# A change to a kernel

A Trainium2 kernel in raw Bass. Each change is traced through the code before it is run; then its result is given, and at the end why.

## The inputs

From the reference program:

~~~python
D_MODEL = 1024
BATCH = 1
SEQ = 256
DEPTH = 4
N_MIXERS = 3
N_SUBLAYERS = 3
N_MOD = 3
Q_BLOCK = 128
LN_EPS = 1e-5
RMS_EPS = 1e-6
DEEPNORM_ALPHA = (2.0 * DEPTH) ** 0.25
DEEPNORM_BETA = (8.0 * DEPTH) ** -0.25
FFN_HIDDEN = ((8 * D_MODEL // 3 + 255) // 256) * 256
FFN_RES_WEIGHT = 0.5
MLA_HEADS = D_MODEL // 128
MLA_Q_RANK = 3 * D_MODEL // 8
MLA_KV_RANK = D_MODEL // 4
MLA_NOPE_DIM = 128
MLA_ROPE_DIM = 64
MLA_V_DIM = 128
ROPE_THETA = 10000.0
DIFF_HEAD_DIM = 64
DIFF_HEADS = D_MODEL // (2 * DIFF_HEAD_DIM)
LAMBDA_STD = 0.1
SSM_INNER = 2 * D_MODEL
SSM_HEAD_DIM = 64
SSM_HEADS = SSM_INNER // SSM_HEAD_DIM
SSM_STATE = 128
SSM_GROUPS = 4
SSM_CONV = 4
SSM_CHUNK = 128
SSM_CONV_DIM = SSM_INNER + 2 * SSM_GROUPS * SSM_STATE
N_MLA_LAYERS = (DEPTH + 2) // 3
N_DIFF_LAYERS = (DEPTH + 1) // 3
N_SSM_LAYERS = DEPTH // 3
DEPTH_2 = 1
N_MEM = 256
GN_EPS = 1e-5
ATT_HEADS = 8
ATT_HEAD_DIM = 64
ATT_WIDTH = ATT_HEADS * ATT_HEAD_DIM
ROT_DIM = ATT_HEAD_DIM // 4
def setup_inputs(seed=0):
    out = dict(first_inputs(seed))
    for name, value in second_inputs(seed + 1).items():
        if name != "x":
            out[name + "_2"] = value
    return out
def setup_inputs(seed=0):
    import zlib
    import numpy as np
    out = dict(_drawn_inputs(seed))
    spreads = {}
    factors = {'mla_q_norm_g': 8.0,
     'mla_kv_norm_g': 8.0,
     'diff_lambda_q': 8.0,
     'diff_lambda_k': 8.0,
     'diff_subln_g': 8.0,
     'ssm_conv_b': 8.0,
     'ssm_d_skip': 8.0,
     'ssm_norm_g': 8.0,
     'ret_gn_g_2': 2.854}
    for name, (base, spread) in spreads.items():
        noise = np.random.default_rng([zlib.crc32(name.encode()), seed]).standard_normal(out[name].shape)
        drawn = base * np.exp(spread * noise) if base else spread * noise
        out[name] = __import__('jax').numpy.asarray(drawn.astype(out[name].dtype))
    for name, factor in factors.items():
        out[name] = (out[name] * factor).astype(out[name].dtype)
    return out
~~~

## The kernel

This version passes the check below. Parts that the changes do not touch are left out, as marked.

~~~python
import math
from contextlib import ExitStack
import numpy as np
import concourse.bass as bass
from concourse import mybir
F32 = mybir.dt.float32
F32R = mybir.dt.float32r
I32 = mybir.dt.int32
ACT = mybir.ActivationFunctionType
ALU = mybir.AluOpType
AX = mybir.AxisListType.X
ds = bass.ds
P = 128
D = 1024
DC = D // P
S = 256
ST = S // P
DEPTH = 4
SUB = 3
# ... lines 20 to 23 left out
ALPHA = (2.0 * DEPTH) ** 0.25
NEG = -1e30
HALF = 1024
SLOT = 2 * HALF
RAW = 4
# ... lines 29 to 37 left out
def constants():
# ... lines 39 to 45 left out
    low = np.where(i[None, :] <= i[:, None], 0.0, NEG)
# ... lines 47 to 64 left out
    first = list(c)
# ... lines 66 to 97 left out
        at, o = {}, 0
# ... lines 99 to 107 left out
LNG, LNB, MISC = 288, 384, 480
CONVW = MISC + NROWS
VCOLS = CONVW + 96
def column(name, at=0):
# ... lines 112 to 115 left out
        o += r
ATT = ("scores", "maxed", "exped", "probs", "turned", "turned_out", "mixed", "mixed_out")
# ... lines 118 to 131 stand in the diff
                fin_sq=4, fin_sum=4, fin_std=4, fin_n=4, fin_hi=4, fin_lo=4, **{k: 8 for k in ATT}),
    "mem": dict(mem_std=1, mem_n=1),
# ... lines 134 to 146 left out
    after = {}
# ... lines 148 to 152 left out
        self.kind, self.args = kind, args
        self.n = n
        self.lin = {}
# ... lines 156 to 158 left out
class Plan:
    def __init__(self, steps):
        self.steps, self.total = [], {}
        self.mods = SUB * DEPTH
        self.blocks, self.width = [], []
        self.used = []
        self.load_at = []
        self.slot = [0] * RAW
# ... lines 167 to 174 stand in the diff
                self.total[k] = self.total.get(k, 0) + v
            self.steps.append(st)
# ... lines 177 to 182 left out
    def block(self, loads, units):
        b = len(self.blocks)
        self.blocks.append(loads)
        self.width.append({"dt": DC * SSM_H, "q_up": QUP}.get(loads[0][0], SLOT))
        self.slot[b % RAW] += 16 * len(loads)
        self.load_at.append(self.slot[b % RAW])
        self.used.append((self.lin + units[0], self.lin + units[1]))
        self.lin += units[-1]
        return b
    def linear(self, st, name, loads, units=(1, 2), pairs=1):
# ... lines 193 to 197 left out
        st.lin[name] = g
        return g
    def project(self, st, w, k):
# ... lines 201 to 207 stand in the diff
        pass
    def cols(self, st, name, w, lo, hi):
# ... lines 210 to 219 left out
    def plan_hyb(self, st, w):
        for i, k in enumerate(("aqk", "av", "rqk", "rv", "rg")):
            lo, hi = (0, 1024, 1536, 2560, 3072)[i], (1024, 1536, 2560, 3072, 3584)[i]
# ... lines 223 to 240 left out
def walk(eng, g, turn, first=2, last=0):
    rounds = (g.n - first - last) // 4
    if rounds < 2:
        first, rounds = g.n, 0
    elif not last:
        first = g.n - 4 * rounds
    for i in range(first):
        turn(i, None)
    if rounds:
        with eng.Fori(0, rounds) as it:
            for i in range(first, first + 4):
                turn(i, it)
        for i in range(first + 4 * rounds, g.n):
            turn(i, None)
def program(nc, plan, A, out, first, second):
    steps = plan.steps
    NB = len(plan.blocks)
    ctx = ExitStack()
    with ctx:
        def sem(name):
            return ctx.enter_context(nc.semaphore(name))
# ... lines 262 to 264 left out
        def at(name, shape, offset, dt=F32):
            assert base <= offset and offset + 4 * int(np.prod(shape[1:])) <= base + 4 * 53200 - 64
            return nc.alloc_sbuf_tensor_at(name, shape, dt, offset=offset)
        def room(nbytes):
            o = top[0]
            top[0] += (nbytes + 31) // 32 * 32
            return o
# ... lines 272 to 276 left out
        H_hi, H_lo = at("H_hi", [P, DC, S], o_hh, F32R), at("H_lo", [P, DC, S], o_hl, F32R)
        ax = at("ax", [P, DC, S], room(4 * DC * S))
# ... lines 279 to 281 left out
        hf = at("hf", [P, DC, S], o_hf)
# ... lines 283 to 290 left out
        K1 = at("K1", [P, first[2]], room(4 * first[2]))
        V = at("V", [P, VCOLS], room(4 * VCOLS))
# ... lines 293 to 299 stand in the diff
        acc = at("acc", [P, 3, S], room(12 * S))
        pool_tick = at("pool_tick", [P, 16], room(64))
        sq = at("sq", [P, DC, S], o_s1 + 4 * DC * S)
# ... lines 303 to 342 left out
        ps = ctx.enter_context(nc.psum_tensor("ps", [P, 8, 512], F32))
        def kc(name, lo=0, hi=None):
            o, w = first[1][name]
            return K1[:, o + lo:o + (w if hi is None else hi)]
        def kc2(name, lo=0, hi=None):
            o, w = second[1][name]
            return K2[:, o + lo:o + (w if hi is None else hi)]
        ident, ones = kc("ident"), kc("ones")
# ... lines 351 to 358 stand in the diff
            return (6, 2)[h % 2]
        def mixed_bank(h):
            return (3, 7)[h % 2]
        def vcol(o, n=1):
            return V[:, o:o + n]
        w_loaded = [sem(f"w_loaded{i}") for i in range(RAW)]
        w_hi, w_lo = sem("w_hi"), sem("w_lo")
        products = sem("products")
# ... lines 367 to 371 left out
        dve_step, act_step, pool_step = sem("dve_step"), sem("act_step"), sem("pool_step")
# ... lines 373 to 398 left out
        block = ctx.enter_context(nc.Block())
# ... lines 400 to 478 left out
        def _(pool):
            n = min(plan.mods, SUB * DEPTH)
            if n > 1:
                pool.wait_ge(s["cond_ready"], 1)
                with pool.Fori(1, n) as sub:
                    pool.wait_ge(s["mod_sum"], sub * 2)
                    pool.wait_ge(s["ax_ready"], sub)
                    for k in range(DC):
                        for half in range(2):
# ... lines 488 to 491 left out
                            if k == 0:
                                for i, r in enumerate(pieces):
                                    first = nc.gpsimd.tensor_scalar(total[:, r], w[:, r], cond[:, 0:1], 1.0, ALU.mult, ALU.mult)
# ... lines 495 to 505 left out
        def _(act):
            step = [0]
            def link(ins):
                step[0] += 1
                ins.then_inc(act_step, 1)
                act.wait_ge(act_step, step[0])
            def copy(dst, src):
                return nc.scalar.activation(dst, src, ACT.Copy)
# ... lines 514 to 519 left out
            def ready_table(func):
                nc.scalar.activation(tiny[:, 20:21], kc("misc", 4, 5), func)
# ... lines 522 to 529 left out
            def attend(n, heads, scale, kind):
                maps = 2 if kind == "diff" else 1
                full = kind == "xatt"
                width = 512 if full else CW
                tiles = ((0, S), (S, 2 * S)) if full else ((0, P), (P, CW))
                def exps(h):
                    act.wait_ge(s["maxed"], n["maxed"] + h + 1)
                    for m in range(maps):
                        for t, (a, b) in enumerate(tiles):
                            src = ps[:, 4 + h % 2, a:b] if full else prob[:, h % 4, m * width + a:m * width + b]
                            i = nc.scalar.activation(prob[:, h % 4, m * width + a:m * width + b], src, ACT.Exp,
                                                     bias=stat[:, h % 4, 4 + 2 * m + t:5 + 2 * m + t], scale=scale,
# ... lines 542 to 561 left out
            def act_init(st, n):
# ... lines 563 to 576 left out
                nc.scalar.activation(cosm[:, :], ang[:, 1, :], ACT.Sin, bias=kc("misc", 3, 4), scale=-1.0).then_inc(s["rope_sin"], 1)
                convert(0)
# ... lines 579 to 597 stand in the diff
                    p = g.p + i
                    u = g.l + 2 * (i + 1)
                    act.wait_ge(products, u if it is None else 8 * it + u)
# ... lines 601 to 672 left out
            def fin_stats(n, i, scale, eps):
                act.wait_ge(s["fin_sum"], n["fin_sum"] + i + 1)
                nc.scalar.activation(z[:, 2 * i:2 * i + 2, :], ps[:, 4 + i, :].rearrange("p (c n) -> p c n", c=2), ACT.Sqrt,
                                     bias=kc("misc", eps, eps + 1), scale=scale).then_inc(s["fin_std"], 1)
# ... lines 677 to 729 left out
            def act_hyb(st, n):
                L = st.lin
# ... lines 732 to 753 left out
            def act_xatt(st, n):
                L = st.lin
# ... lines 756 to 763 left out
            def act_pre(st, n):
                parts = steps[steps.index(st) - 1].kind == "post"
                for q in range(4):
                    act.wait_ge(s["ax_ready"], n["ax_ready"] - (3 - q) * parts)
                    nc.scalar.activation(sq[:, 2 * q:2 * q + 2, :], ax[:, 2 * q:2 * q + 2, :], ACT.Square).then_inc(s["squared"], 1)
                ready_table(ACT.Sqrt)
                act.wait_ge(s["x_sum"], n["x_sum"] + 1)
                nc.scalar.activation(std[:, 0, :], ps[:, 5, 0:S], ACT.Sqrt, bias=kc("misc", 2, 3), scale=1.0 / D).then_inc(s["std"], 1)
# ... lines 772 to 782 stand in the diff
            def act_store(st, n):
                act.wait_ge(s["out_turned"], n["out_turned"] + 1)
                copy(x_out[:, :, :], ps[:, 4:8, :].rearrange("p (t b) n -> p t (b n)", t=ST)).then_inc(s["out_ready"], 1)
# ... lines 786 to 790 left out
        def _(dve):
            step = [0]
            def link(ins):
                step[0] += 1
                ins.then_inc(dve_step, 1)
                dve.wait_ge(dve_step, step[0])
            tt, ts, stt = nc.vector.tensor_tensor, nc.vector.tensor_scalar, nc.vector.scalar_tensor_tensor
            def convert(b, it=None):
                if b >= NB:
                    return
                dve.wait_ge(w_hi, b + 1 if it is None else 4 * it + b + 1)
                r = slice(0, plan.width[b])
                tt(wlo[b % RAW][:, r], raw[b % RAW][:, r], whi[b % RAW][:, r].bitcast(F32), ALU.subtract).then_inc(w_lo, 1)
            def coefficients(sub, n):
# ... lines 805 to 827 stand in the diff
                    dve.wait_ge(s[ready], n[ready] + q + 1)
                    link(tt(f, f if q > 1 else sq[:, 0:2, :], sq[:, 2 * q:2 * q + 2, :], ALU.add))
                tt(acc[:, 1, :], acc[:, 1, :], acc[:, 2, :], ALU.add).then_inc(s["folded"], 1)
# ... lines 831 to 841 stand in the diff
                    i = ts(hf[:, c, :], z[:, c, :], G1[:, c:c + 1], B1[:, c:c + 1], ALU.mult, ALU.add)
                    if c % 2:
                        i.then_inc(s["hf"], 1)
                for q in range(4):
# ... lines 846 to 852 stand in the diff
                    ring = len(mod_first)
                    dve.wait_ge(first_loaded[u % ring], 16 * (u // ring + 1))
                    w = mod_first[u % ring]
                    if k == 0:
                        ts(mod_acc[:, half, :], w, cond[:, 0:1], None, ALU.mult).then_inc(mod_used, 1)
# ... lines 858 to 878 left out
                nc.vector.tensor_reduce(tiny[:, 4:6], lamrow[:, 0:2, :], AX, ALU.add).then_inc(s["lam_sum"], 1)
                dve.wait_ge(s["lam_exp"], 1)
                link(tt(tiny[:, 2:3], tiny[:, 7:8], tiny[:, 6:7], ALU.subtract))
# ... lines 882 to 887 stand in the diff
                convert(1)
# ... lines 889 to 892 left out
                spread(n)
# ... lines 894 to 943 stand in the diff
                    p = g.p + 2 * j + 1
                    v = plan.free_val[p - 1]
                    dve.wait_ge(banks_free[(p - 1) % 2], v if it is None else 2 * it + v)
                    u = g.l + 4 * (j + 1)
                    dve.wait_ge(products, u if it is None else 8 * it + u)
                    tt(am[:, j % 2], sg[:, j % 2], ps[:, bank(p):bank(p) + 2, 0:S], ALU.mult).then_inc(banks_free[p % 2], 1)
                def product_lo(j, it=None):
                    v = n["a_hi"] + j + 1
                    dve.wait_ge(s["a_hi"], v if it is None else 2 * it + v)
                    r = slice(2 * j, 2 * j + 2) if it is None else ds(it * 4 + 2 * j, 2)
# ... lines 954 to 959 stand in the diff
                        product_lo(i // 2 - 1, it)
                walk(dve, g, turn)
# ... lines 962 to 966 left out
            def attend(n, heads, scale, kind):
                maps = 2 if kind == "diff" else 1
                full = kind == "xatt"
# ... lines 970 to 1031 left out
            def dve_mla(st, n):
# ... lines 1033 to 1045 left out
                def rotate(j):
# ... lines 1047 to 1050 left out
                    link(tt(rtmp[:, 1, 0, :], ps[:, 6 + j % 2, 0:S], sinm[:, :], ALU.mult))
                    tt(QRp[:, j, :], rtmp[:, 0, 0, :], rtmp[:, 1, 0, :], ALU.add).then_inc(s["qr_ready"], 1)
# ... lines 1053 to 1058 stand in the diff
                convert(kv.b + 1)
                latent_n(1, 2, 5)
# ... lines 1061 to 1073 left out
                    if j:
                        rotate(j - 1)
# ... lines 1076 to 1090 stand in the diff
                for i in range(4):
                    dve.wait_ge(s["fin_std"], n["fin_std"] + i + 1)
                    r = slice(2 * i, 2 * i + 2)
                    link(nc.vector.reciprocal(z[:, r, :], z[:, r, :]))
                    stt(O1[:, r, :], O1[:, r, :], tiny[:, 1:2], z[:, r, :], ALU.mult, ALU.mult).then_inc(s["fin_n"], 1)
                    if i:
                        fin_low(n, i - 1)
# ... lines 1098 to 1104 stand in the diff
                    p = g.p + j
                    dve.wait_ge(products, g.l + (j + 1) * g.upb)
# ... lines 1107 to 1177 left out
            def dve_hyb(st, n):
# ... lines 1179 to 1209 left out
                for i in range(4):
                    dve.wait_ge(s["fin_std"], n["fin_std"] + i + 1)
                    link(nc.vector.reciprocal(z[:, 2 * i:2 * i + 2, :], z[:, 2 * i:2 * i + 2, :]))
                    for c in range(2 * i, 2 * i + 2):
                        gain = vcol(column("attn_gn_g_2", c)) if i < 2 else vcol(column("ret_gn_g_2", c - 4))
# ... lines 1215 to 1276 left out
        def _(pe):
            def three(out, w, wo, wn, x_hi, x_lo, first, last, swap=False, rest=False):
                a, b = whi[w][:, wo:wo + wn] if isinstance(wn, int) else wn(whi[w]), None
                b = wlo[w][:, wo:wo + wn] if isinstance(wn, int) else wn(wlo[w])
                for i, (l, r) in enumerate(((a, x_hi), (a, x_lo), (b, x_hi))):
                    if swap:
                        l, r = r, l
                    m = pe.matmul(out, l, r, start=first and i == 0, stop=last and i == 2, skip_group_check=rest)
                return m
            def wait_banks(p, it=None):
                if plan.free_need[p] or it is not None:
                    v = plan.free_need[p]
                    pe.wait_ge(banks_free[p % 2], v if it is None else 2 * it + v)
# ... lines 1290 to 1325 stand in the diff
                            if h == 0 or per == 1:
                                v = count + k // per + 1
                                pe.wait_ge(ready, v if it is None else 4 * it + v)
                            wait_split(b, h, it)
                        if i == 0 and h == 0 and c == 4:
                            wait_banks(g.p + 1)
                        if it is None:
# ... lines 1333 to 1345 stand in the diff
            def pe_init(st, n):
                pe.wait_ge(c_loaded, 32)
                pe.transpose(ps[:, 3, 0:DC], crow[:, :], ident[0:DC, 0:DC]).then_inc(s["c_turned"], 1)
# ... lines 1349 to 1362 left out
                mod_sums(16, 24)
            def folded(n, signal):
# ... lines 1365 to 1384 stand in the diff
                def parts(h):
# ... lines 1386 to 1439 left out
            def pe_mla(st, n):
# ... lines 1441 to 1446 left out
                def rotate(j):
                    p = q.p + j
                    pe.wait_ge(banks_free[p % 2], plan.free_val[p])
                    if j >= 2:
                        pe.wait_ge(s["qr_ready"], n["qr_ready"] + j - 1)
# ... lines 1452 to 1458 stand in the diff
                for j in range(kv.n):
# ... lines 1460 to 1494 left out
                project(st, H_hi, H_lo, s["mixed_out"], n["mixed_out"], 1)
# ... lines 1496 to 1511 stand in the diff
                fin_sums(n)
# ... lines 1513 to 1519 stand in the diff
                wait_split(g.b, 0)
                for t in range(ST):
# ... lines 1522 to 1570 left out
                for i in range(4):
# ... lines 1572 to 1574 left out
                    for c in range(4):
                        m = pe.matmul(ps[:, 4 + i % 2, 0:S], ones, sqg[:, i % 2, c, :], start=c == 0, stop=c == 3)
                    m.then_inc(s["fin_sum"], 1)
# ... lines 1578 to 1584 stand in the diff
                row(L["rg"], H_hi, H_lo)
                read(L["rg"])
# ... lines 1587 to 1614 left out
                for i in range(2):
                    pe.matmul(ps[:, 4 + i, :], ones, O1[:, 4 + 2 * i:6 + 2 * i, :], start=True, stop=True).then_inc(s["fin_mean"], 1)
                pe.wait_ge(s["fin_cent"], n["fin_cent"] + 2)
                fin_sums(n, kc("half"))
                project(st, H_hi, H_lo, s["fin_lo"], n["fin_lo"], 2)
            def pe_mem(st, n):
# ... lines 1621 to 1628 stand in the diff
                            for t in range(ST):
                                m = pe.transpose(ps[:, 4 + c // 2, c % 2 * S + t * P:c % 2 * S + t * P + P], mem[:, t, c * P:c * P + P], ident)
# ... lines 1631 to 1656 left out
def schedule(A):
    def ffn(s):
# ... lines 1659 to 1676 left out
def kernel(**inputs):
# ... lines 1678 to 1681 left out
    for name in _INS:
        a = np.ascontiguousarray(inputs[name])
        arrays[f"in_{name}_dram"] = a
        A[name] = nc.dram_tensor(f"in_{name}_dram", a.shape, mybir.dt.from_np(a.dtype), kind="ExternalInput").ap()
    out = nc.dram_tensor("out_0_dram", (1, S, D), F32, kind="ExternalOutput").ap()
    (first, at1), (second, at2) = constants()
    plan = Plan(schedule(A))
    program(nc, plan, A, out, (nc.inline_tensor(first, name="constants_first").ap(), at1, first.shape[1]),
            (nc.inline_tensor(second, name="constants_second").ap(), at2, second.shape[1]))
    r = _run(nc, [arrays], core_ids=[0])
    return r.results[0]["out_0_dram"]
~~~

## The check

Each version is built for the chip and then run in the instruction-level simulator with its race detector on. The run must end, and the outputs must be finite and agree with the reference within bounds. A version can fail by a data race, a semaphore race, a deadlock, NaN or inf, wrong values, a read of memory that it has not written, or a refusal by the build. The simulator fills memory that was never written with NaN and refuses most reads of bytes that still belong to an earlier tile.

## Change 1, to the kernel above

~~~diff
--- before.py
+++ after.py
@@ -118,14 +118,14 @@
 SIGNALS = {
     "init": dict(c_turned=1, vec_turned=2, vec_ready=3, cond_ready=1, z_in=1, mod_sum=2, angle=1, rope_sin=2, lam_sum=1, lam_exp=1, hf=4, h_hi=4, h_lo=4, ax_ready=1),
     "ffn": dict(a_hi=FP, a_lo=FP),
-    "ln": dict(z_ready=8, zsum=7, folded=1, ln_sum=1, centred=4, squared=4, ln_var=1, std=1, mod_sum=2, hf=4, h_hi=4, h_lo=4, ax_ready=1),
+    "ln": dict(z_ready=8, zsum=7, squared=8, sqsum=7, ln_tok=1, ln_sum=1, ln_var=1, var=1, std=1, diag=1, rstd=1, centred=4, rstd_out=1, mod_sum=2, hf=8, h_hi=8, h_lo=8, ax_ready=1),
     "mla": dict(lat_sq=3, lat_sum=2, kr_rot=1, lat_std=2, lat_n=2, lat_hi=2, lat_lo=2, kr_ready=1, qr_rot=4, qr_ready=4, mixed_hi=MLA_H,
                 **{k: MLA_H for k in ATT}),
     "diff": dict(fin_sq=4, fin_sum=4, fin_std=4, fin_n=4, fin_hi=4, fin_lo=4, **{k: 8 for k in ATT}),
     "ssm": dict(conv_out=12, x_turned=8, x_out=8, dt_in=1, dt_ln=1, adt=1, acum=1, acum_t=1, cb=4, cb_out=4, spread=SSM_H,
                 dec=SSM_H, dec_exp=SSM_H, mixing=SSM_H, ssd=SSM_H, y_out=SSM_H // 2,
                 fin_sq=4, fin_sum=4, fin_std=4, fin_n=4, fin_hi=4, fin_lo=4),
-    "ln_last": dict(z_ready=8, zsum=7, folded=1, ln_sum=1, centred=4, squared=4, ln_var=1, std=1, ax_ready=1),
+    "ln_last": dict(z_ready=8, zsum=7, squared=8, sqsum=7, ln_tok=1, ln_sum=1, ln_var=1, var=1, std=1, diag=1, rstd=1, centred=4, ax_ready=1),
     "pre": dict(folded=1, squared=4, x_sum=1, std=1, hf=4, h_hi=4, h_lo=4),
     "post": dict(folded=1, y_sq=4, y_sum=1, std=1, ax_ready=4),
     "hyb": dict(rot=8, rot_out=8, kq=4, kq_out=4, ret=4, ret_out=4, fin_mean=2, fin_cent=2,
@@ -167,8 +167,11 @@
         self.lin = 0
         self.free_need, self.free_val = [], []
         self.free = [0, 0]
+        parts = 0
         for name, *args in steps:
             st = Step(name, args, {k: self.total.get(k, 0) for k in SEMS})
+            parts = SIGNALS[name].get("h_lo", parts)
+            st.parts = parts
             {"ffn": self.plan_ffn, "mla": self.plan_mla, "diff": self.plan_diff, "ssm": self.plan_ssm, "hyb": self.plan_hyb,
              "xatt": self.plan_xatt}.get(name, self.plan_none)(st, *args)
             for k, v in SIGNALS[name].items():
@@ -201,7 +204,7 @@
         n = k // 2
         g = Linear(n, len(self.blocks), self.lin, len(self.free_need), 2)
         for j in range(n):
-            self.block([("out", w, j)], (1, 2) if j < n - 1 else (DC, DC))
+            self.block([("out", w, j)], (1, 2) if j < n - 2 else (DC, DC) if j == n - 2 else (0, 0))
         self.pair(False), self.pair(False)
         st.lin["out"] = g
     def plan_none(self, st, *args):
@@ -293,7 +296,8 @@
         cond = at("cond", [P, DC], room(32))
         modc = at("modc", [P, 24], room(96))
         G1, B1, G2, B2, gw = (at(k, [P, DC], room(32)) for k in ("G1", "B1", "G2", "B2", "gw"))
-        t8 = at("t8", [P, 2, DC], room(64))
+        t8 = at("t8", [P, DC], room(32))
+        LNA = at("LNA", [P, 2, 96], room(768))
         std = at("std", [P, 2, S], room(8 * S))
         cosm, sinm = at("cosm", [P, S], room(4 * S)), at("sinm", [P, S], room(4 * S))
         tiny = at("tiny", [P, 64], room(256))
@@ -351,8 +355,12 @@
         def bank(p):
             return 2 * (p % 2)
         def ybank(g, c):
+            if c == DC - 1:
+                return ps[:, 6, 0:S]
             b = bank(g.p + c // 4) + c % 4 // 2
             return ps[:, b, c % 2 * S:(c % 2 + 1) * S]
+        def ready(g, c):
+            return g.l + 2 * (g.n - 2) + 1 + (c | 1 if c < DC - 2 else c)
         def score_bank(h, m=0, maps=1):
             return 4 + h % 2 if maps == 1 else 4 * (1 - h % 2) + m
         def turned_bank(h):
@@ -579,19 +587,20 @@
                 convert(1)
                 split_h(n)
             def act_ln(st, n):
-                for q in range(4):
-                    act.wait_ge(s["centred"], n["centred"] + q + 1)
-                    nc.scalar.activation(sq[:, 2 * q:2 * q + 2, :], z[:, 2 * q:2 * q + 2, :], ACT.Square).then_inc(s["squared"], 1)
                 ready_table(ACT.Sqrt)
-                act.wait_ge(s["ln_var"], n["ln_var"] + 1)
-                nc.scalar.activation(std[:, 0, :], ps[:, 5, 0:S], ACT.Sqrt, bias=kc("misc", 1, 2), scale=1.0 / D).then_inc(s["std"], 1)
+                for c in range(DC):
+                    act.wait_ge(s["z_ready"], n["z_ready"] + c + 1)
+                    nc.scalar.activation(sq[:, c, :], z[:, c, :], ACT.Square).then_inc(s["squared"], 1)
+                act.wait_ge(s["var"], n["var"] + 1)
+                nc.scalar.activation(tiny[:, 38:40], tiny[:, 36:38], ACT.Sqrt, bias=kc("misc", 1, 2)).then_inc(s["std"], 1)
                 if st.kind == "ln":
+                    if steps[steps.index(st) + 1].kind in ("ffn", "ssm"):
+                        ready_table(ACT.Silu)
                     for c in range(DC):
-                        if c % 2 == 0:
-                            act.wait_ge(s["hf"], n["hf"] + c // 2 + 1)
-                        i = nc.scalar.activation(H_hi[:, c, :], hf[:, c, :], ACT.Identity, bias=B1[:, c:c + 1])
-                        if c % 2:
-                            i.then_inc(s["h_hi"], 1)
+                        act.wait_ge(s["hf"], n["hf"] + c + 1)
+                        nc.scalar.activation(H_hi[:, c, :], hf[:, c, :], ACT.Identity, bias=B1[:, c:c + 1]).then_inc(s["h_hi"], 1)
+                    act.wait_ge(s["rstd"], n["rstd"] + 1)
+                    copy(std[:, 1, :], ps[:, 5, S:2 * S]).then_inc(s["rstd_out"], 1)
             def act_ffn(st, n):
                 g = st.lin["in"]
                 def gate(i, it=None):
@@ -772,11 +781,15 @@
                 split_h(n)
             def act_post(st, n):
                 g = steps[steps.index(st) - 1].lin["out"]
-                for q in range(4):
-                    act.wait_ge(products, g.l + 2 * (g.n - 1) + 2 + 2 * q)
+                for q in range(3):
+                    act.wait_ge(products, ready(g, 2 * q))
                     b = bank(g.p + q // 2) + q % 2
                     nc.scalar.activation(sq[:, 2 * q:2 * q + 2, :], ps[:, b, :].rearrange("p (c n) -> p c n", c=2), ACT.Square)\
                         .then_inc(s["y_sq"], 1)
+                for c in (6, 7):
+                    act.wait_ge(products, ready(g, c))
+                    i = nc.scalar.activation(sq[:, c, :], ybank(g, c), ACT.Square)
+                i.then_inc(s["y_sq"], 1)
                 ready_table(ACT.Sqrt)
                 act.wait_ge(s["y_sum"], n["y_sum"] + 1)
                 nc.scalar.activation(std[:, 0, :], ps[:, 5, 0:S], ACT.Sqrt, bias=kc("misc", 2, 3), scale=1.0 / D).then_inc(s["std"], 1)
@@ -805,23 +818,14 @@
                 if sub < SUB * DEPTH:
                     dve.wait_ge(s["mod_sum"], n["mod_sum"] + 1)
                     i, j = divmod(sub, SUB)
-                    link(tt(modc[:, 0:16], ps[:, 6, 0:16], vcol(72 * i + 24 * j, 16), ALU.add))
-                    link(ts(t8[:, 0, :], modc[:, 8:16], 1.0, None, ALU.add))
+                    link(tt(modc[:, 0:16], ps[:, 7, 0:16], vcol(72 * i + 24 * j, 16), ALU.add))
                     if sub:
-                        g, b = vcol(LNG + 8 * (sub - 1), 8), vcol(LNB + 8 * (sub - 1), 8)
-                        tt(G1[:, :], t8[:, 0, :], g, ALU.mult)
-                        link(tt(t8[:, 1, :], t8[:, 0, :], b, ALU.mult))
-                        tt(B1[:, :], t8[:, 1, :], modc[:, 0:8], ALU.add)
-                        ts(G2[:, :], g, ALPHA, None, ALU.mult)
-                        link(ts(B2[:, :], b, ALPHA, None, ALU.mult))
+                        tt(G1[:, :], modc[:, 8:16], vcol(LNG + 8 * (sub - 1), 8), ALU.mult)
+                        link(tt(t8[:, :], modc[:, 8:16], vcol(LNB + 8 * (sub - 1), 8), ALU.mult))
+                        link(tt(B1[:, :], t8[:, :], modc[:, 0:8], ALU.add))
                     else:
-                        nc.vector.tensor_copy(G1[:, :], t8[:, 0, :])
-                        nc.vector.tensor_copy(B1[:, :], modc[:, 0:8])
-                        nc.vector.memset(G2[:, :], ALPHA)
-                        link(nc.vector.memset(B2[:, :], 0.0))
-                else:
-                    nc.vector.tensor_copy(G2[:, :], vcol(LNG + 8 * (sub - 1), 8))
-                    link(nc.vector.tensor_copy(B2[:, :], vcol(LNB + 8 * (sub - 1), 8)))
+                        nc.vector.tensor_copy(G1[:, :], modc[:, 8:16])
+                        link(nc.vector.tensor_copy(B1[:, :], modc[:, 0:8]))
             def fold(n, ready):
                 f = acc[:, 1:3, :]
                 for q in range(1, 4):
@@ -831,11 +835,11 @@
             def gates(sub, n):
                 dve.wait_ge(s["mod_sum"], n["mod_sum"] + 2)
                 i, j = divmod(sub, SUB)
-                link(tt(modc[:, 16:24], ps[:, 7, 0:8], vcol(72 * i + 24 * j + 16, 8), ALU.add))
+                link(tt(modc[:, 16:24], ps[:, 6, S:S + 8], vcol(72 * i + 24 * j + 16, 8), ALU.add))
                 ts(gw[:, :], modc[:, 16:24], 1.0 if j == 1 else 0.5, None, ALU.mult)
-            def residual():
+            def residual(gain, bias):
                 for c in range(DC):
-                    i = ts(ax[:, c, :], z[:, c, :], G2[:, c:c + 1], B2[:, c:c + 1], ALU.mult, ALU.add)
+                    i = ts(ax[:, c, :], z[:, c, :], gain[:, c:c + 1], bias[:, c:c + 1], ALU.mult, ALU.add)
                 i.then_inc(s["ax_ready"], 1)
             def spread(n):
                 for c in range(DC):
@@ -846,7 +850,7 @@
                     dve.wait_ge(s["h_hi"], n["h_hi"] + q + 1)
                     r = slice(2 * q, 2 * q + 2)
                     tt(H_lo[:, r, :], hf[:, r, :], H_hi[:, r, :].bitcast(F32), ALU.subtract).then_inc(s["h_lo"], 1)
-                residual()
+                residual(G2, B2)
             def dve_init(st, n):
                 def modulation(u):
                     k, half = u // 2, u % 2
@@ -882,6 +886,11 @@
                 ts(tiny[:, 0:1], tiny[:, 2:3], lam_init, None, ALU.subtract)
                 dve.wait_ge(s["vec_ready"], 3)
                 ts(tiny[:, 1:2], vcol(column("diff_subln_g")), 1.0 - lam_init, None, ALU.mult)
+                ts(LNA[:, :, :], vcol(LNG, 192).rearrange("p (a c) -> p a c", a=2), ALPHA, None, ALU.mult)
+                nc.vector.memset(G2[:, :], ALPHA)
+                nc.vector.memset(B2[:, :], 0.0)
+                scale = vcol(0, 288).rearrange("p (s c) -> p s c", c=24)[:, :, 8:16]
+                link(ts(scale, scale, 1.0, None, ALU.add))
                 for u in range(8, 2 * DC - 2):
                     modulation(u)
                 convert(0)
@@ -894,50 +903,87 @@
                 gates(0, n)
             def dve_ln(st, n):
                 sub = st.args[0]
-                def running(c):
+                g = steps[steps.index(st) - 1].lin["out"]
+                def gated(c):
+                    if c == 0:
+                        dve.wait_ge(s["ax_ready"], n["ax_ready"])
+                    dve.wait_ge(products, ready(g, c))
+                    stt(z[:, c, :], ybank(g, c), gw[:, c:c + 1], ax[:, c, :], ALU.mult, ALU.add).then_inc(s["z_ready"], 1)
+                def zsum(c):
                     dve.wait_ge(s["z_ready"], n["z_ready"] + c + 1)
                     if c > 1:
                         dve.wait_ge(s["zsum"], n["zsum"] + c - 1)
                     tt(acc[:, 0, :], acc[:, 0, :] if c > 1 else z[:, 0, :], z[:, c, :], ALU.add).then_inc(s["zsum"], 1)
-                g = steps[steps.index(st) - 1].lin["out"]
-                for c in range(DC):
-                    if c == 0:
-                        dve.wait_ge(s["ax_ready"], n["ax_ready"])
-                    dve.wait_ge(products, g.l + 2 * (g.n - 1) + 1 + (c | 1))
-                    stt(z[:, c, :], ybank(g, c), gw[:, c:c + 1], ax[:, c, :], ALU.mult, ALU.add).then_inc(s["z_ready"], 1)
+                def sqsum(c):
+                    dve.wait_ge(s["squared"], n["squared"] + c + 1)
                     if c > 1:
-                        running(c - 1)
-                running(DC - 1)
-                dve.wait_ge(s["ln_sum"], n["ln_sum"] + 1)
-                dve.wait_ge(s["z_ready"], n["z_ready"] + DC)
+                        dve.wait_ge(s["sqsum"], n["sqsum"] + c - 1)
+                    tt(acc[:, 1, :], acc[:, 1, :] if c > 1 else sq[:, 0, :], sq[:, c, :], ALU.add).then_inc(s["sqsum"], 1)
                 mean = ps[:, 4, 0:S].unsqueeze(1).to_broadcast([P, 2, S])
-                for q in range(4):
+                def centre(q):
+                    if q == 0:
+                        dve.wait_ge(s["ln_sum"], n["ln_sum"] + 1)
+                        dve.wait_ge(s["z_ready"], n["z_ready"] + DC)
+                        dve.wait_ge(s["squared"], n["squared"] + DC)
                     r = slice(2 * q, 2 * q + 2)
                     stt(z[:, r, :], mean, -1.0 / D, z[:, r, :], ALU.mult, ALU.add).then_inc(s["centred"], 1)
-                fold(n, "squared")
-                coefficients(sub + 1, n)
+                rstd = ps[:, 5, S:2 * S]
+                def full(c):
+                    dve.wait_ge(s["centred"], n["centred"] + c // 2 + 1)
+                    stt(hf[:, c, :], z[:, c, :], G1[:, c:c + 1], rstd, ALU.mult, ALU.mult).then_inc(s["hf"], 1)
+                def low(c):
+                    dve.wait_ge(s["h_hi"], n["h_hi"] + c + 1)
+                    stt(H_lo[:, c, :], hf[:, c, :], B1[:, c:c + 1], H_hi[:, c, :].bitcast(F32), ALU.add, ALU.subtract).then_inc(s["h_lo"], 1)
+                gated(0), gated(1), zsum(1)
+                gated(2), gated(3), zsum(2), zsum(3), sqsum(1)
+                gated(4), gated(5), zsum(4), zsum(5), sqsum(2), sqsum(3)
+                gated(6), zsum(6), sqsum(4), sqsum(5), sqsum(6)
+                gated(7), zsum(7), sqsum(7)
+                dve.wait_ge(s["ln_tok"], n["ln_tok"] + 1)
+                link(ts(tiny[:, 32:34], ps[:, 6, S + 16:S + 18], 1.0 / D, None, ALU.mult))
+                tt(tiny[:, 34:36], tiny[:, 32:34], tiny[:, 32:34], ALU.mult).then_inc(dve_step, 1)
+                step[0] += 1
+                centre(0)
+                dve.wait_ge(dve_step, step[0])
+                dve.wait_ge(s["ln_var"], n["ln_var"] + 1)
+                link(stt(tiny[:, 36:38], ps[:, 5, 0:2], 1.0 / D, tiny[:, 34:36], ALU.mult, ALU.subtract))
+                ts(tiny[:, 36:38], tiny[:, 36:38], 0.0, None, ALU.max).then_inc(s["var"], 1)
+                centre(1)
                 dve.wait_ge(s["std"], n["std"] + 1)
-                link(nc.vector.reciprocal(std[:, 1, :], std[:, 0, :]))
+                link(nc.vector.reciprocal(tiny[:, 40:42], tiny[:, 38:40]))
+                for t in range(ST):
+                    i = ts(std[:, 0, t * P:t * P + P], ident, tiny[:, 40 + t:41 + t], None, ALU.mult)
+                i.then_inc(s["diag"], 1)
+                if st.kind == "ln":
+                    coefficients(sub + 1, n)
+                    dve.wait_ge(s["rstd"], n["rstd"] + 1)
+                    full(0), full(1), centre(2), low(0), full(2), low(1), full(3), low(2), centre(3), full(4), low(3)
+                    for c in range(5, DC):
+                        full(c), low(c - 1)
+                    low(DC - 1)
+                    return
+                centre(2), centre(3)
+                dve.wait_ge(s["rstd"], n["rstd"] + 1)
+                dve.wait_ge(s["centred"], n["centred"] + 4)
+                for c in range(DC):
+                    i = stt(z[:, c, :], z[:, c, :], vcol(LNG + 8 * sub + c), rstd, ALU.mult, ALU.mult)
+                link(i)
+                for c in range(DC):
+                    i = ts(ax[:, c, :], z[:, c, :], vcol(LNB + 8 * sub + c), None, ALU.add)
+                i.then_inc(s["ax_ready"], 1)
+            def carry(st):
+                ln = steps[steps.index(st) - 1]
+                if ln.kind != "ln":
+                    return
+                sub = ln.args[0]
+                dve.wait_ge(s["rstd_out"], ln.n["rstd_out"] + 1)
                 rstd = std[:, 1, :].unsqueeze(1).to_broadcast([P, 4, S])
-                dve.wait_ge(s["centred"], n["centred"] + 4)
-                if st.kind == "ln":
-                    for q, lo in ((0, False), (1, False), (0, True), (2, False), (1, True), (3, False), (2, True), (3, True)):
-                        if not lo:
-                            for c in (2 * q, 2 * q + 1):
-                                i = stt(hf[:, c, :], z[:, c, :], G1[:, c:c + 1], std[:, 1, :], ALU.mult, ALU.mult)
-                            i.then_inc(s["hf"], 1)
-                        else:
-                            dve.wait_ge(s["h_hi"], n["h_hi"] + q + 1)
-                            for c in (2 * q, 2 * q + 1):
-                                i = stt(H_lo[:, c, :], hf[:, c, :], B1[:, c:c + 1], H_hi[:, c, :].bitcast(F32), ALU.add, ALU.subtract)
-                            i.then_inc(s["h_lo"], 1)
                 for h in range(2):
                     r = slice(4 * h, 4 * h + 4)
                     i = tt(z[:, r, :], z[:, r, :], rstd, ALU.mult)
                 link(i)
-                if st.kind == "ln":
-                    gates(sub + 1, n)
-                residual()
+                gates(sub + 1, ln.n)
+                residual(LNA[:, 0, 8 * sub:8 * sub + 8], LNA[:, 1, 8 * sub:8 * sub + 8])
             def dve_ffn(st, n):
                 g = st.lin["in"]
                 def product(j, it=None):
@@ -954,6 +1000,8 @@
                     tt(A_lo[:, r, :], am[:, j % 2], A_hi[:, r, :].bitcast(F32), ALU.subtract).then_inc(s["a_lo"], 1)
                 def turn(i, it=None):
                     convert(g.b + i + 2, it)
+                    if i == 0 and it is None:
+                        carry(st)
                     if i % 2 == 1:
                         product(i // 2, it)
                     if i % 2 == 0 and i >= 2:
@@ -1053,6 +1101,7 @@
                 for i in range(2):
                     nc.vector.memset(KRz[64 - 64 * i:128 - 64 * i, i, :], 0.0)
                 convert(kv.b - 1)
+                carry(st)
                 latent_n(0, 0, 2)
                 latent_lo(0, 0, 2)
                 convert(kv.b)
@@ -1076,15 +1125,17 @@
                 rotate(3)
                 attend(n, MLA_H, 192.0 ** -0.5, "mla")
                 projected(st)
-            def splits(g):
+            def splits(g, st=None):
                 for i in range(g.n):
                     convert(g.b + i + 2)
+                    if st and i == 0:
+                        carry(st)
             def fin_low(n, i):
                 dve.wait_ge(s["fin_hi"], n["fin_hi"] + i + 1)
                 r = slice(2 * i, 2 * i + 2)
                 tt(H_lo[:, r, :], O1[:, r, :], H_hi[:, r, :].bitcast(F32), ALU.subtract).then_inc(s["fin_lo"], 1)
             def dve_diff(st, n):
-                splits(st.lin["qk"])
+                splits(st.lin["qk"], st)
                 splits(st.lin["v"])
                 attend(n, 8, 64.0 ** -0.5, "diff")
                 dve.wait_ge(s["mixed_out"], n["mixed_out"] + 8)
@@ -1098,7 +1149,7 @@
                 fin_low(n, 3)
                 projected(st)
             def dve_ssm(st, n):
-                splits(st.lin["z"])
+                splits(st.lin["z"], st)
                 g = st.lin["xbc"]
                 for j in range(g.n):
                     convert(g.b + j + 2)
@@ -1290,36 +1341,52 @@
             def wait_split(b, h, it=None):
                 if h == 0:
                     pe.wait_ge(w_lo, b + 1 if it is None else 4 * it + b + 1)
-            def columns(g, i, x_hi, x_lo, it=None, tokens=False, wait=None, between=None):
+            def columns(g, i, x_hi, x_lo, it=None, tokens=False, first=None, between=None):
                 b, p = g.b + i, g.p + i
                 wait_banks(p, it)
-                for h in range(2):
-                    if h and between:
+                wait_split(b, 0, it)
+                order = [(h, c, k) for h in range(2) for c in range(2) for k in range(4 * h, 4 * h + 4)]
+                if first:
+                    order = [(k // 4, c, k) for k in range(DC) for c in range(2)]
+                for j, (h, c, k) in enumerate(order):
+                    if first and c == 0:
+                        whole(first, k)
+                    if between and j == DC:
                         between()
-                    wait_split(b, h, it)
-                    order = [(c, k) for c in range(2) for k in range(4 * h, 4 * h + 4)]
-                    for c, k in sorted(order, key=lambda x: x[1] // 2) if wait else order:
-                        if wait and c == 0 and k % 2 == 0:
-                            pe.wait_ge(wait[0], wait[1] + k // 2 + 1)
-                        o = ps[:, bank(p) + c, 0:S]
-                        if tokens:
-                            t = slice(c * P, c * P + P)
-                            m = three(o, b % RAW, k * 256, 256, x_hi[:, k, t], x_lo[:, k, t], k == 0, k == 7, swap=True)
-                        else:
-                            m = three(o, b % RAW, k * 256 + c * P, P, x_hi[:, k, :], x_lo[:, k, :], k == 0, k == 7)
-                    m.then_inc(products, 1)
+                    o = ps[:, bank(p) + c, 0:S]
+                    if tokens:
+                        t = slice(c * P, c * P + P)
+                        m = three(o, b % RAW, k * 256, 256, x_hi[:, k, t], x_lo[:, k, t], k == 0, k == 7, swap=True)
+                    else:
+                        m = three(o, b % RAW, k * 256 + c * P, P, x_hi[:, k, :], x_lo[:, k, :], k == 0, k == 7)
+                    if j % DC == DC - 1:
+                        m.then_inc(products, 1)
+            def whole(st, k):
+                pe.wait_ge(s["h_lo"], st.n["h_lo"] - st.parts + k * st.parts // DC + 1)
+            def opening(st, g):
+                for i in range(2):
+                    wait_banks(g.p + i)
+                    wait_split(g.b + i, 0)
+                for k in range(DC):
+                    whole(st, k)
+                    for i in range(2):
+                        for c in range(2):
+                            m = three(ps[:, bank(g.p + i) + c, 0:S], (g.b + i) % RAW, k * 256 + c * P, P, H_hi[:, k, :], H_lo[:, k, :],
+                                      k == 0, k == 7)
+                            if k == DC - 1:
+                                m.then_inc(products, 1)
             def project(st, x_hi, x_lo, ready, count, per):
                 g = st.lin["out"]
                 def turn(i, it=None):
                     b = g.b + i
-                    last = it is None and i == g.n - 1
+                    if it is None and i == g.n - 2:
+                        ending(b)
+                    if it is None and i >= g.n - 2:
+                        return
+                    order = [(h, c) for h in range(2) for c in range(DC)]
                     if i == 0:
                         order = [(h, 4 * q + c) for q in range(2) for h in range(2) for c in range(4)]
                         wait_banks(g.p)
-                    elif last:
-                        order = [(h, c) for c in range(DC) for h in range(2)]
-                    else:
-                        order = [(h, c) for h in range(2) for c in range(DC)]
                     for h, c in order:
                         k = 2 * i + h
                         if c == 0:
@@ -1333,13 +1400,24 @@
                             xh, xl = x_hi[:, k, :], x_lo[:, k, :]
                         else:
                             xh, xl = (x[:, ds(it * 8 + k, 1), :].rearrange("p a n -> p (a n)") for x in (x_hi, x_lo))
-                        m = three(ybank(g, c), b % RAW, h * HALF + c * P, P, xh, xl, k == 0 and c % 2 == 0, last and h == 1, rest=True)
-                        if last and h == 1 or not last and c == DC - 1:
+                        m = three(ybank(g, c), b % RAW, h * HALF + c * P, P, xh, xl, k == 0 and (c % 2 == 0 or c == DC - 1), False, rest=True)
+                        if c == DC - 1:
                             m.then_inc(products, 1)
+                def ending(b):
+                    pe.wait_ge(ready, count + (2 * g.n - 1) // per + 1)
+                    for i in range(2):
+                        wait_split(b + i, 0)
+                    for c in range(DC):
+                        for i in range(2):
+                            for h in range(2):
+                                k = 2 * (g.n - 2 + i) + h
+                                m = three(ybank(g, c), (b + i) % RAW, h * HALF + c * P, P, x_hi[:, k, :], x_lo[:, k, :],
+                                          False, i == 1 and h == 1, rest=True)
+                        m.then_inc(products, 1)
                 walk(pe, g, turn, 1, 2)
             def mod_sums(lo, hi, signal=True):
                 for c in range(lo, hi):
-                    b, o = (6, c) if c < 16 else (7, c - 16)
+                    b, o = (7, c) if c < 16 else (6, S + c - 16)
                     m = pe.matmul(ps[:, b, o:o + 1], mod_acc[:, c // 12, c % 12 * P:c % 12 * P + P], ones[:, 0:1], start=True, stop=True)
                 if signal:
                     m.then_inc(s["mod_sum"], 1)
@@ -1365,20 +1443,30 @@
                 pe.wait_ge(s["folded"], n["folded"] + 1)
                 pe.matmul(ps[:, 5, 0:S], ones, acc[:, 1, :], start=True, stop=True).then_inc(s[signal], 1)
             def pe_ln(st, n):
-                more = st.args[0] + 1 < min(plan.mods, SUB * DEPTH)
+                more = st.kind == "ln"
                 if more:
                     pe.wait_ge(mod_used, 16 * (st.args[0] + 2))
-                    mod_sums(0, 5, False)
+                    mod_sums(8, 12, False)
                 pe.wait_ge(s["zsum"], n["zsum"] + 7)
+                for t in range(ST):
+                    m = pe.matmul(ps[:, 6, S + 16 + t:S + 17 + t], acc[:, 0, t * P:t * P + P], ones[:, 0:1], start=True, stop=True)
+                m.then_inc(s["ln_tok"], 1)
                 pe.matmul(ps[:, 4, 0:S], ones, acc[:, 0, :], start=True, stop=True).then_inc(s["ln_sum"], 1)
+                pe.wait_ge(s["sqsum"], n["sqsum"] + 7)
+                for t in range(ST):
+                    m = pe.matmul(ps[:, 5, t:t + 1], acc[:, 1, t * P:t * P + P], ones[:, 0:1], start=True, stop=True)
+                m.then_inc(s["ln_var"], 1)
                 if more:
-                    mod_sums(5, 16)
-                folded(n, "ln_var")
+                    mod_sums(12, 16, False)
+                    mod_sums(0, 8)
+                pe.wait_ge(s["diag"], n["diag"] + 1)
+                pe.matmul(ps[:, 5, S:2 * S], ones, std[:, 0, :], start=True, stop=True).then_inc(s["rstd"], 1)
                 if more:
                     mod_sums(16, 24)
             def pe_ffn(st, n):
                 g = st.lin["in"]
-                walk(pe, g, lambda i, it: columns(g, i, H_hi, H_lo, it, wait=(s["h_lo"], n["h_lo"] - 4) if i == 0 else None))
+                opening(st, g)
+                walk(pe, g, lambda i, it: None if it is None and i < 2 else columns(g, i, H_hi, H_lo, it))
                 project(st, A_hi, A_lo, s["a_lo"], n["a_lo"], 2)
             def attend(n, heads, kind, after=lambda h: None):
                 full = kind == "xatt"
@@ -1452,7 +1540,7 @@
                     else:
                         pe.wait_ge(s["kr_ready"], n["kr_ready"] + 1)
                     pe.matmul(ps[:, 6 + j % 2, 0:S], kc("rot_mla"), QRp[:, j, :], start=True, stop=True).then_inc(s["qr_rot"], 1)
-                columns(g, 0, H_hi, H_lo, wait=(s["h_lo"], n["h_lo"] - 4))
+                columns(g, 0, H_hi, H_lo, first=st)
                 columns(g, 1, H_hi, H_lo, between=lambda: latent_sum(0, 0, 2))
                 columns(g, 2, H_hi, H_lo)
                 pe.wait_ge(s["lat_lo"], n["lat_lo"] + 1)
@@ -1496,16 +1584,18 @@
             def read(g, pairs=1):
                 for p in range(g.p, g.p + pairs * g.n)[-2:]:
                     pe.wait_ge(banks_free[p % 2], plan.free_val[p])
-            def row(g, x_hi, x_lo, tokens=False, wait=None):
-                for i in range(g.n):
-                    columns(g, i, x_hi, x_lo, None, tokens, wait if i == 0 else None)
+            def row(g, x_hi, x_lo, tokens=False, first=None):
+                if first:
+                    opening(first, g)
+                for i in range(2 if first else 0, g.n):
+                    columns(g, i, x_hi, x_lo, None, tokens)
             def fin_sums(n, first=None):
                 for i in range(4):
                     pe.wait_ge(s["fin_sq"], n["fin_sq"] + i + 1)
                     pe.matmul(ps[:, 4 + i, :], first if first is not None and i < 2 else ones, sq[:, 2 * i:2 * i + 2, :],
                               start=True, stop=True).then_inc(s["fin_sum"], 1)
             def pe_diff(st, n):
-                row(st.lin["qk"], H_hi, H_lo, wait=(s["h_lo"], n["h_lo"] - 4))
+                row(st.lin["qk"], H_hi, H_lo, first=st)
                 row(st.lin["v"], H_hi, H_lo, tokens=True)
                 read(st.lin["v"])
                 attend(n, 8, "diff")
@@ -1513,7 +1603,7 @@
                 project(st, H_hi, H_lo, s["fin_lo"], n["fin_lo"], 2)
             def pe_ssm(st, n):
                 L = st.lin
-                row(L["z"], H_hi, H_lo, wait=(s["h_lo"], n["h_lo"] - 4))
+                row(L["z"], H_hi, H_lo, first=st)
                 row(L["xbc"], H_hi, H_lo)
                 g = L["dt"]
                 wait_banks(g.p)
@@ -1578,7 +1668,7 @@
                 project(st, A_hi, A_lo, s["fin_lo"], n["fin_lo"], 4)
             def pe_hyb(st, n):
                 L = st.lin
-                row(L["aqk"], H_hi, H_lo, wait=(s["h_lo"], n["h_lo"] - 4))
+                row(L["aqk"], H_hi, H_lo, first=st)
                 row(L["av"], H_hi, H_lo, tokens=True)
                 row(L["rqk"], H_hi, H_lo)
                 row(L["rv"], H_hi, H_lo, tokens=True)
@@ -1621,8 +1711,10 @@
                 pass
             def pe_xatt(st, n):
                 L = st.lin
-                for i in range(L["q"].n):
-                    columns(L["q"], i, H_hi, H_lo, wait=(s["h_lo"], n["h_lo"] - 4) if i == 0 else None)
+                opening(st, L["q"])
+                for i in range(1, L["q"].n):
+                    if i > 1:
+                        columns(L["q"], i, H_hi, H_lo)
                     if i == 1:
                         pe.wait_ge(s["mem_n"], n["mem_n"])
                         for c in range(DC):
~~~

### Trace

1. Hunks in order.
 - `SIGNALS`: ln gets per-chunk `squared`, `hf`, `h_hi`, `h_lo` (8 each) and new `sqsum, ln_tok, var, diag, rstd, rstd_out`; `folded` goes.
 - `Plan`: `st.parts`; the last two out blocks get units (DC, DC) and (0, 0).
 - Buffers: `t8` shrinks, `LNA` is new (768 bytes).
 - `ybank(g, 7)` moves to bank 6, columns 0:S; `ready` is new.
 - `act_ln`, `act_post`: per-chunk squares, token-wise sqrt, rstd copy.
 - DVE: mod sums move to bank 7 and bank 6 S:S+8; init folds +1 into `V`; `dve_ln` is rewritten; `carry` moves the residual into the next step.
 - PE: `columns`, `opening`, `ending`, `mod_sums`, `pe_ln`, and their callers.

2. Product counts. Out blocks before the last two add 2 each, so the ending starts at g.l + 2(n-2). `ending` increments once per c. `ready(g,c)` gives base+2 for c=0,1; base+4 for c=2,3; base+6 for c=4,5; base+7 for c=6; base+8 for c=7. Chunks 0..5 share banks in pairs, so waiting for the odd one keeps PE out of the bank being read. Chunk 6 is alone in its bank and chunk 7 alone in bank 6. Units (8,8) then (0,0) give both blocks `used` = base+8, after every read of their weights. Closed.

3. The loop in `project`: `walk(pe, g, turn, 1, 2)` keeps at least the last two turns static, so `i == g.n - 2` is met with `it is None`. For ffn n=11: rounds (11-3)//4=2, first=1, loop covers 1..8, tail 9 and 10; `ending` runs at 9. Its wait is 21//2+1 = 11 signals, equal to FP; for 8 chunks per=1 it is 8; for ssm, 16 chunks per=4, it is 4. Would n=2 break it? Then turn 0 would be the ending, and no matmul would have start=True. mla, diff and hyb have 8 chunks (n=4), ssm 16. xatt's width is in left-out lines; its `if i > 1: columns(L["q"], ...)` suggests more than two q blocks but does not prove it.

4. Accumulation in bank 6. The start is `k == 0 and (c % 2 == 0 or c == DC - 1)`, so chunk 7 clears its own bank. The Trainium skill's PSUM page says a start clears bits for the whole bank; chunk 6 is in another bank, and no other PE start hits bank 6 until `pe_ln` after the ending. The bank-6 mod sums use S:S+8 after that. Closed.

5. Is bank 6 free when `project` first writes chunk 7? In mla, `turned_bank(6)` is 6, but PE issues mixing of head 6 only after its turned copy is out, before `project`. In ffn nothing but the gate sum occupies it, and `a_lo` follows `carry` on DVE. In diff and hyb, `fin_sums` writes banks 4+i, so i=2 is bank 6, read by ACT in `fin_stats`. Project's first turn needs only `fin_lo` 1. DVE gives that after `fin_std` 2 and `fin_hi` 1. If ACT issues all four `fin_stats` before its first `fin_hi`, bank 6 has been read; if it interleaves them, PE can write during the read. Those ACT lines are left out. It stays an open possibility, not a shown fault.

6. `opening`. At k=7 it increments in order block 0 c0, c1, block 1 c0, c1: l+1..l+4. Block 0 complete at l+2 matches `u = g.l + 2 * (i + 1)`. Of block 0, only k=7, c=1 is still needed at l+1. Four banks 0..3 each have one group. The ffn walk has n=22, five rounds, first=2, and the static turns 0,1 are replaced. `whole` for parts=8 waits base+k+1, for parts=4 base+k//2+1; the preceding ln, init or pre sets `parts`. In `columns(first=st)`, j=7 is k=3, c=1, so the half count holds. Closed.

7. `dve_ln` sums. `sqsum(1)` waits squared 2; `sqsum(7)` waits squared 8 and sqsum 6. Could ACT square z before it is centred away? `centre(0)` waits `squared` 8 and `z_ready` 8. `acc[:,0]` and `acc[:,1]` are read by PE only after counts of 7. ACT now writes `sq` while the ending may still run; `sq` sits at `o_s1 + 4*DC*S`, whose neighbours are left out.

8. Variance. `ln_tok` puts per-token sums [128,1] at bank 6 S+16, S+17, after zsum 7 and so after DVE's `gated(7)` read of bank 6. DVE scales, squares, then subtracts from `ps[:,5,0:2]/D`, clamps at 0, and ACT adds its eps. Each dependent DVE op has `link` or the explicit `dve_step` wait. diag(rstd) under `ones` sums columns and broadcasts rstd to all partitions. `stt` operands have one PSUM tensor each, legal by the same page. Closed.

9. Bank collisions in ln. PE writes bank 5 S:2S only after `diag`, which follows the DVE read of bank 5 0:2. PE's bank-6 mod sums follow `diag` too, hence the ln_tok read. `coefficients` reads bank 7 after the mod_sum signal given by `mod_sums(0, 8)`; PE then touches 5 and 6. Does ACT's copy of bank 5 meet DVE's `full` reads? ACT first waits hf for c=7, the last `full`; `low` reads no PSUM. Closed.

10. `full`/`low` order: full(4) follows centre(2), full(6) follows centre(3), matching `c // 2 + 1`. H_hi gets hf+B1 by ACT, and `low` gives the remainder after h_hi c+1. No cycle: ACT needs hf c, DVE needs h_hi c-1.

11. `coefficients` without +1: init adds 1 to columns 8:16 of each 24 in `V[:, 0:288]` after vec_ready 3, linked. G1=(1+scale)g, B1=(1+scale)b+shift. LNA takes columns 288..479 times ALPHA, `[P,2,96]`, indexed 8*sub. G2 and B2 are now set only in init, used only by `spread`. Closed.

12. `carry`. It waits `ln.n["rstd_out"]+1`; ACT's copy follows hf 8, already signalled. `gates` waits mod_sum 2, PE's last act in `pe_ln`. `ax_ready` moves into the next step, yet the next ln waits `n["ax_ready"]`, which counts it, and the Pool's wait for `sub` is met in that step. Could PE overwrite bank 6 first? In mla, `rotate` follows `lat_lo`, after `carry` on DVE; in ffn the project follows `a_lo`. ACT's next `std` writes in mla are in left-out lines. LNA minus t8 savings adds 736 bytes; the total cannot be formed.

13. `act_post` squares 6 and 7 separately with one `y_sq`, keeping 4. The DVE side of post is left out; only if it reads through `ybank` does it follow chunk 7.

14. Weighing. Every count, bank and buffer order that is printed closes. The riskiest new access is chunk 7 in bank 6: against attention it closes at the turned copy before mixing, and against `gated(7)` at `pe.wait_ge(s["zsum"], n["zsum"] + 7)`. The residual risk is bank 6 against `fin_stats` in diff and hyb, a possible data race rather than a shown one. The forecast is a pass.

Verdict before the run: it passes the check (chance of passing: 70 in 100).

### Result

The version passed the check. It also gave the right result on a Trainium2 chip.

## Why change 1 passed

A near version failed with a data race:

~~~text
RaceCondition: Single-core race (core 0)
READ(tiny_91) without proper synchronization with prior op WRITE(tiny_91) which is DVE instruction #141, but this READ is only synchronized with DVE instructions through #140.
Prior Instruction I-4249 : DVE TensorTensor wait:S[dve_step]>=14 out=[dt.float32@tiny_91_set+34:[[64, 128], [1, 2]]] in=[dt.float32@tiny_91_set+32:[[64, 128], [1, 2]], dt.float32@tiny_91_set+32:[[64, 128], [1, 2]]] op=AluOpType.mult 
[cut]
~~~

From that version to this one:

~~~diff
--- before.py
+++ after.py
@@ -942,6 +942,8 @@
                 dve.wait_ge(s["ln_tok"], n["ln_tok"] + 1)
                 link(ts(tiny[:, 32:34], ps[:, 6, S + 16:S + 18], 1.0 / D, None, ALU.mult))
-                tt(tiny[:, 34:36], tiny[:, 32:34], tiny[:, 32:34], ALU.mult)
+                tt(tiny[:, 34:36], tiny[:, 32:34], tiny[:, 32:34], ALU.mult).then_inc(dve_step, 1)
+                step[0] += 1
                 centre(0)
+                dve.wait_ge(dve_step, step[0])
                 dve.wait_ge(s["ln_var"], n["ln_var"] + 1)
                 link(stt(tiny[:, 36:38], ps[:, 5, 0:2], 1.0 / D, tiny[:, 34:36], ALU.mult, ALU.subtract))
~~~

The easiest place to break is the small variance chain in `dve_ln`. `tt(tiny[:, 34:36], tiny[:, 32:34], tiny[:, 32:34], ALU.mult)` writes the squared means, and `link(stt(tiny[:, 36:38], ps[:, 5, 0:2], 1.0 / D, tiny[:, 34:36], ...))` reads them with only `centre(0)` between. The waits inside `centre(0)` are on `ln_sum`, `z_ready` and `squared`, and its own increment is on `centred`. None of these waits, nor the one on `ln_var`, reports that the squares have landed, and nothing waits for the increment on `centred` before the read.

Here the writer carries `.then_inc(dve_step, 1)`, `step[0] += 1` keeps the count, and `dve.wait_ge(dve_step, step[0])` after `centre(0)` makes the reader wait while that work overlaps.

The near version lacked all three. Its message names the writer, I-4249, DVE instruction #141, `out` at `tiny_91_set+34`, and says the read is synchronized only through #140. The message is cut before the reader; it is likely that `stt`.

The rule comes from the message: on VectorE the same engine's program order does not cover a read after a write. The Trainium skill's VectorE page likewise says the DRAIN does not make it safe, but measured that one intervening DVE op removes the stale read. `centre(0)` is such an op, so harm from the near version on a chip is open (not run). The version with the wait gave the right result on a chip.

The trace in hindsight. The forecast was right. Step 8 decided it: "Each dependent DVE op has `link` or the explicit `dve_step` wait" covers exactly the pair the near version raced on, though step 14 called chunk 7 in bank 6 the riskiest access instead. Recounted: `ready` gives base+2, 4, 6, 7 and 8; the ffn `project` loop covers turns 1 to 8 and ends at turn 9; the ending waits for 11, 8 and 4; the new SBUF growth is 736 bytes.

Step 5's mixing order, step 7's neighbours of `sq`, step 12's later `std` writes and step 13's post reads rested on left-out lines. The run reported no race in bank 6 and no wrong values from the xatt width of step 3; it does not show which left-out line orders them.

To carry over. When a VectorE chain is split to slip independent work between a small write and its read, check that the reader still waits for an increment on the writer or on a later VectorE compute instruction (not a nop), or that an explicit drain stands between them; here the waits inside the work in between do not cover it.
